# Start-up of layer 0: weight-tile and gain loads moved between DMA queues, the first weight tile split entirely on the Vector engine, and the first PE turns and warm-up matmuls reordered

A Trainium2 kernel in raw Bass, reviewed for correctness before it was run.

## The reference

~~~python
import jax, jax.numpy as jnp
from jax import lax
import numpy as np
D_MODEL = 1024
BATCH = 1
SEQ = 256
DEPTH = 2
HEAD_DIM = 64
N_HEADS = D_MODEL // HEAD_DIM
N_HEADS_MOBA = N_HEADS // 2
N_HEADS_DIL = N_HEADS - N_HEADS_MOBA
D_MOBA = N_HEADS_MOBA * HEAD_DIM
D_DIL = N_HEADS_DIL * HEAD_DIM
D_FF = 4 * D_MODEL
MOBA_BLOCK = 256
MOBA_TOPK = 3
MOBA_Q_BLOCK = 32
DILATED_CONFIGS = ((128, 1), (512, 4), (2048, 16))
DIL_Q_BLOCK = 64
ROPE_THETA = 10000.0
NORM_EPS = 1e-6
NEG_INF = -1e30
kernel_name = "hymba_moba_dilated_hybrid"
def rms_norm(x, g):
    xf = x.astype(jnp.float32)
    y = xf * lax.rsqrt(jnp.mean(xf * xf, axis=-1, keepdims=True) + NORM_EPS)
    return (y * g.astype(jnp.float32)).astype(x.dtype)
def rope_tables(seq):
    inv = 1.0 / (ROPE_THETA ** (jnp.arange(0, HEAD_DIM, 2, dtype=jnp.float32) / HEAD_DIM))
    ang = jnp.arange(seq, dtype=jnp.float32)[:, None] * inv[None, :]
    return jnp.cos(ang), jnp.sin(ang)
def apply_rope(x, cos, sin):
    x1, x2 = jnp.split(x.astype(jnp.float32), 2, axis=-1)
    out = jnp.concatenate([x1 * cos - x2 * sin, x2 * cos + x1 * sin], axis=-1)
    return out.astype(x.dtype)
def split_heads(t, n_heads):
    b, s, _ = t.shape
    return t.reshape(b, s, n_heads, HEAD_DIM).transpose(0, 2, 1, 3)
def merge_heads(t):
    b, h, s, hd = t.shape
    return t.transpose(0, 2, 1, 3).reshape(b, s, h * hd)
def moba_attention(q, k, v):
    b, h, s, hd = q.shape
    nb = -(-s // MOBA_BLOCK)
    pad = nb * MOBA_BLOCK - s
    k_blocks = jnp.pad(k, ((0, 0), (0, 0), (0, pad), (0, 0))).reshape(b, h, nb, MOBA_BLOCK, hd)
    v_blocks = jnp.pad(v, ((0, 0), (0, 0), (0, pad), (0, 0))).reshape(b, h, nb, MOBA_BLOCK, hd)
    k_mean = jnp.mean(k_blocks.astype(jnp.float32), axis=3)
    q_block_id = jnp.arange(s) // MOBA_BLOCK
    gate = jnp.einsum('bhsd,bhnd->bhsn', q.astype(jnp.float32), k_mean)
    past = jnp.arange(nb)[None, :] < q_block_id[:, None]
    gate = jnp.where(past, gate, NEG_INF)
    topk = min(MOBA_TOPK, nb)
    _, sel = lax.top_k(gate, topk)
    sel_valid = sel < q_block_id[:, None]
    gather_blocks = jax.vmap(jax.vmap(lambda blocks, idx: blocks[idx]))
    scale = HEAD_DIM ** -0.5
    def one_block(start):
        qb = lax.dynamic_slice_in_dim(q, start, MOBA_Q_BLOCK, axis=2)
        selb = lax.dynamic_slice_in_dim(sel, start, MOBA_Q_BLOCK, axis=2)
        validb = lax.dynamic_slice_in_dim(sel_valid, start, MOBA_Q_BLOCK, axis=2)
        t = start + jnp.arange(MOBA_Q_BLOCK)
        own = start // MOBA_BLOCK
        k_own = lax.dynamic_index_in_dim(k_blocks, own, axis=2, keepdims=False)
        v_own = lax.dynamic_index_in_dim(v_blocks, own, axis=2, keepdims=False)
        k_sel = gather_blocks(k_blocks, selb)
        v_sel = gather_blocks(v_blocks, selb)
        s_sel = jnp.einsum('bhqd,bhqkjd->bhqkj', qb, k_sel).astype(jnp.float32) * scale
        s_sel = jnp.where(validb[..., None], s_sel, NEG_INF).reshape(b, h, MOBA_Q_BLOCK, topk * MOBA_BLOCK)
        s_own = jnp.einsum('bhqd,bhjd->bhqj', qb, k_own).astype(jnp.float32) * scale
        own_pos = own * MOBA_BLOCK + jnp.arange(MOBA_BLOCK)
        s_own = jnp.where(own_pos[None, :] <= t[:, None], s_own, NEG_INF)
        p = jax.nn.softmax(jnp.concatenate([s_sel, s_own], axis=-1), axis=-1).astype(v.dtype)
        p_sel = p[..., :topk * MOBA_BLOCK].reshape(b, h, MOBA_Q_BLOCK, topk, MOBA_BLOCK)
        p_own = p[..., topk * MOBA_BLOCK:]
        return (jnp.einsum('bhqkj,bhqkjd->bhqd', p_sel, v_sel)
                + jnp.einsum('bhqj,bhjd->bhqd', p_own, v_own))
    starts = jnp.arange(s // MOBA_Q_BLOCK) * MOBA_Q_BLOCK
    out = lax.map(one_block, starts)
    return jnp.moveaxis(out, 0, 2).reshape(b, h, s, hd)
def dilated_attention(q, k, v):
    b, h, s, hd = q.shape
    scale = HEAD_DIM ** -0.5
    def one_block(start):
        qb = lax.dynamic_slice_in_dim(q, start, DIL_Q_BLOCK, axis=2)
        t = start + jnp.arange(DIL_Q_BLOCK)
        outs, lses = [], []
        for window, dilation in DILATED_CONFIGS:
            n_keys = window // dilation + 1
            idx = t[:, None] - dilation * jnp.arange(n_keys)[None, :]
            valid = idx >= 0
            idx = jnp.maximum(idx, 0)
            kg = jnp.take(k, idx, axis=2)
            vg = jnp.take(v, idx, axis=2)
            sc = jnp.einsum('bhqd,bhqnd->bhqn', qb, kg).astype(jnp.float32) * scale
            sc = jnp.where(valid, sc, NEG_INF)
            lse = jax.nn.logsumexp(sc, axis=-1)
            p = jnp.exp(sc - lse[..., None])
            outs.append(jnp.einsum('bhqn,bhqnd->bhqd', p, vg.astype(jnp.float32)))
            lses.append(lse)
        w = jax.nn.softmax(jnp.stack(lses, axis=0), axis=0)
        out = jnp.einsum('gbhq,gbhqd->bhqd', w, jnp.stack(outs, axis=0))
        return out.astype(v.dtype)
    starts = jnp.arange(s // DIL_Q_BLOCK) * DIL_Q_BLOCK
    out = lax.map(one_block, starts)
    return jnp.moveaxis(out, 0, 2).reshape(b, h, s, hd)
def hybrid_layer(x, attn_norm, w_in, moba_out_norm, dil_out_norm, w_out,
                 mlp_norm, w_up, w_down, cos, sin):
    h = rms_norm(x, attn_norm)
    proj = h @ w_in
    qa, ka, va, qd, kd, vd = jnp.split(
        proj, [D_MOBA, 2 * D_MOBA, 3 * D_MOBA, 3 * D_MOBA + D_DIL, 3 * D_MOBA + 2 * D_DIL], axis=-1)
    qa = apply_rope(split_heads(qa, N_HEADS_MOBA), cos, sin)
    ka = apply_rope(split_heads(ka, N_HEADS_MOBA), cos, sin)
    va = split_heads(va, N_HEADS_MOBA)
    qd = apply_rope(split_heads(qd, N_HEADS_DIL), cos, sin)
    kd = apply_rope(split_heads(kd, N_HEADS_DIL), cos, sin)
    vd = split_heads(vd, N_HEADS_DIL)
    out_a = rms_norm(merge_heads(moba_attention(qa, ka, va)), moba_out_norm)
    out_d = rms_norm(merge_heads(dilated_attention(qd, kd, vd)), dil_out_norm)
    x = x + jnp.concatenate([out_a, out_d], axis=-1) @ w_out
    h = rms_norm(x, mlp_norm)
    x = x + jnp.square(jax.nn.relu(h @ w_up)) @ w_down
    return x
def setup_inputs(seed: int = 0) -> dict:
    key = jax.random.key(seed)
    ks = jax.random.split(key, 10)
    f32 = jnp.float32
    return {
        "x": jax.random.normal(ks[0], (BATCH, SEQ, D_MODEL), f32),
        "attn_norm": 1.0 + 0.02 * jax.random.normal(ks[1], (DEPTH, D_MODEL), f32),
        "w_in": jax.random.normal(ks[2], (DEPTH, D_MODEL, 3 * D_MODEL), f32) * D_MODEL ** -0.5,
        "moba_out_norm": 1.0 + 0.02 * jax.random.normal(ks[3], (DEPTH, D_MOBA), f32),
        "dil_out_norm": 1.0 + 0.02 * jax.random.normal(ks[4], (DEPTH, D_DIL), f32),
        "w_out": jax.random.normal(ks[5], (DEPTH, D_MODEL, D_MODEL), f32) * (2 * D_MODEL) ** -0.5,
        "mlp_norm": 1.0 + 0.02 * jax.random.normal(ks[6], (DEPTH, D_MODEL), f32),
        "w_up": jax.random.normal(ks[7], (DEPTH, D_MODEL, D_FF), f32) * D_MODEL ** -0.5,
        "w_down": jax.random.normal(ks[8], (DEPTH, D_FF, D_MODEL), f32) * D_FF ** -0.5,
        "final_norm": 1.0 + 0.02 * jax.random.normal(ks[9], (D_MODEL,), f32),
    }
def reference(x, attn_norm, w_in, moba_out_norm, dil_out_norm, w_out,
              mlp_norm, w_up, w_down, final_norm):
    cos, sin = rope_tables(x.shape[1])
    for l in range(DEPTH):
        x = hybrid_layer(x, attn_norm[l], w_in[l], moba_out_norm[l], dil_out_norm[l], w_out[l],
                         mlp_norm[l], w_up[l], w_down[l], cos, sin)
    return rms_norm(x, final_norm)
_drawn_inputs = setup_inputs
def setup_inputs(seed=0):
    import zlib
    import numpy as np
    out = dict(_drawn_inputs(seed))
    spreads = {}
    factors = {}
    for name, (base, spread) in spreads.items():
        noise = np.random.default_rng([zlib.crc32(name.encode()), seed]).standard_normal(out[name].shape)
        drawn = base * np.exp(spread * noise) if base else spread * noise
        out[name] = __import__('jax').numpy.asarray(drawn.astype(out[name].dtype))
    for name, factor in factors.items():
        out[name] = (out[name] * factor).astype(out[name].dtype)
    return out
~~~

## The kernel before

This version passed the check below.

Parts that the change does not touch are left out, as marked.

~~~python
import math
import numpy as np
import concourse.bass as bass
from concourse import mybir
from contextlib import ExitStack
F32 = mybir.dt.float32
F32R = mybir.dt.float32r
BF16 = mybir.dt.bfloat16
ALU = mybir.AluOpType
ACT = mybir.ActivationFunctionType
P = 128
D_MODEL = 1024
SEQ = 256
DEPTH = 2
HEAD_DIM = 64
HALF = HEAD_DIM // 2
N_HEADS = D_MODEL // HEAD_DIM
SET_HEADS = N_HEADS // 2
D_SET = SET_HEADS * HEAD_DIM
D_FF = 4 * D_MODEL
SCALE = HEAD_DIM ** -0.5
DILATED_CONFIGS = ((128, 1), (512, 4), (2048, 16))
ROPE_THETA = 10000.0
NORM_EPS = 1e-6
NEG_INF = -1e30
TOK = SEQ // P
KT = D_MODEL // P
BANK = 512
CHUNK = 2048
UNIT = CHUNK // 2
RING = 4
UNITS_HELD = 2 * RING
GROUPS = 3 * D_MODEL // BANK
IN_CHUNKS = 2 * GROUPS
OUT_CHUNKS = D_MODEL * D_MODEL // (P * CHUNK)
ATT_UNITS = 2 * (IN_CHUNKS + OUT_CHUNKS)
UPS = D_FF // BANK * 2
CHUNKS = IN_CHUNKS + OUT_CHUNKS + 2 * UPS
UNITS = 2 * CHUNKS
FIRST_UP = IN_CHUNKS + OUT_CHUNKS
WARM_UP = 8
HI_AHEAD = 6
LO_AHEAD = 4
VISITS = CHUNKS // RING
MLP_TURNS = (UPS - 2) // 2
SPLIT_TURNS = MLP_TURNS - 1
GROUP_COLUMNS = [3, 4, 5, 0, 1, 2]
ROPE_GROUPS = {0: 0, 1: 1, 3: 2, 4: 3}
V_GROUPS = {2: 0, 5: 1}
QK_STEPS = [19, 21, 23, 25, 29, 31, 33, 35, 43, 44, 45, 46, 48, 49, 50, 51]
QK_AT = {s: h for h, s in enumerate(QK_STEPS)}
NORM_AT = {s + 1: h for s, h in QK_AT.items()}
TURN_GROUP = 4
TURN_GROUPS = 3 * N_HEADS // TURN_GROUP
TURN_RING = 3 * 4 // TURN_GROUP
PT_AT = {s + 3 + h // 12: h - h // 4 - 1 for s, h in QK_AT.items() if h % 4}
PV_AT = {29: (0, 1), 42: (2, 3), 50: (4, 5), 56: (6, 7)}
QUADS_AT = {19: 0, 29: 4, 42: 8, 48: 12}
SQUARES_LATE = {30: (0, 1), 43: (2, 3), 51: (4, 5), 57: (6, 7)}
LAST_PAIR = {p: pairs[-1] for pairs in PV_AT.values() for p in pairs}
CROSS_AT = [{36: ((4, 0),), 40: ((4, 1),)},
            {8: ((0, 0), (0, 1)), 13: ((1, 0),), 16: ((1, 1),), 36: ((4, 0),), 40: ((4, 1),)}]
SUM_AT = [{36: (4, 0), 40: (4, 1)},
          {8: (0, 0), 9: (0, 1), 14: (1, 0), 16: (1, 1), 36: (4, 0), 40: (4, 1)}]
APART = {(l, *half): n for n, (l, half) in enumerate((l, half) for l in range(DEPTH) for half in SUM_AT[l].values())}
ROPE_ROW = 9
ROPE_AT = {10: (0, 0), 14: (1, 0), 15: (0, 1), 18: (1, 1), 28: (3, 0), 32: (3, 1), 37: (4, 0), 41: (4, 1)}
ROPE_ORDER = {half: n for n, half in enumerate(ROPE_AT.values())}
V_AT = {8 * g + 4 * t + 4: (g, t) for g in V_GROUPS for t in range(TOK)}
TAIL = 56
STAT_D = 47
X_AT = {TAIL + n: n for n in range(2 * TOK)}
PAIRS = N_HEADS // 2
SET_PAIRS = PAIRS // 2
SET_ADDS = SET_PAIRS - 1
HI_LATE = {28: 3, 30: 2}
HI_AT = {s + HI_LATE.get(s, int(s % 8 in (0, 4))): s // 2 + HI_AHEAD for s in range(0, 2 * ATT_UNITS, 2)}
TR_X, TR_M, TRS = 0, KT, 2 * KT
ST_X, ST_D, ST_A, ST_M, STATS = 0, 1, 2, 3, 4
def hybrid_kernel(nc, x_d, w_in, w_out, w_up, w_down, final_g, gain_rows_d, ident_d, masks_d, rope_d,
                  out_d):
    ctx = ExitStack()
    with ctx:
        def sb(name, shape, dt=F32):
            return ctx.enter_context(nc.sbuf_tensor(name, [P, *shape], dt))
        def sem(name):
            return ctx.enter_context(nc.semaphore(name))
        raw = sb("raw", [RING, CHUNK])
        w_hi = sb("w_hi", [RING, CHUNK], F32R)
        w_lo = sb("w_lo", [RING, CHUNK], F32R)
        x = sb("x", [TOK, D_MODEL])
# ... lines 92 to 119 left out
        gain_rows = ctx.enter_context(nc.sbuf_tensor("gain_rows", [n_gains, P], F32))
# ... lines 121 to 130 left out
        psum = ctx.enter_context(nc.psum_tensor("psum", [P, 8, BANK], F32))
# ... lines 132 to 135 left out
        stat = o_bank[:, 0:TOK]
        x_banks, m_banks = banks[4:8], banks[0:4]
        up_banks = [psum[:, 4:6, :], psum[:, 6:8, :]]
        x_loaded = [sem(f"x_loaded{n}") for n in range(3)]
        masks_loaded = sem("masks_loaded")
        gains_loaded = sem("gains_loaded")
        rope_loaded = sem("rope_loaded")
        final_gain_loaded = sem("final_gain_loaded")
        powers_set = sem("powers_set")
        ones_set = sem("ones_set")
        gains_turned = sem("gains_turned")
        gains_kept = sem("gains_kept")
        raw_ready = [sem(f"raw_ready{n}") for n in range(RING)]
        tile_loaded = [sem(f"tile_loaded{n}") for n in range(3)]
        tiles_loaded = sem("tiles_loaded")
        tile_hi = sem("tile_hi")
        tile_split = sem("tile_split")
        ident_made = sem("ident_made")
        first_lo_half = sem("first_lo_half")
        first_ready = [sem(f"first_ready{n}") for n in range(2)]
        first_hi = sem("first_hi")
        hi_done = sem("hi_done")
        split_done = sem("split_done")
        weights_used = sem("weights_used")
        half_done = sem("half_done")
        x_updated = sem("x_updated")
        x_mid = sem("x_mid")
        x_d_added = sem("x_d_added")
        turned = sem("turned")
# ... lines 165 to 202 left out
        x_v = x_d[0].rearrange("(t p) n -> p t n", p=P)
        in_v = w_in.rearrange("l (k p) n -> l p k n", p=P)
        out_v = w_out.rearrange("l (k p) n -> l p k n", p=P)
        up_v = w_up.rearrange("l (k p) n -> l p k n", p=P)
# ... lines 207 to 214 left out
        def qk_half(l, g, hg):
            return l * 8 + ROPE_ORDER[g, hg]
        def as_loaded(part):
            return part.rearrange("p (n i c) -> p n i c", i=2, c=HALF)
        def halves_apart(unit):
            return unit.rearrange("p (i n c) -> p n i c", i=2, c=HALF)
        def tile_apart(w, k):
            part = slice(k // 2 % 2 * UNIT, (k // 2 % 2 + 1) * UNIT)
            return halves_apart(w[:, k // 4, part])[:, k % 2 * SET_HEADS:(k % 2 + 1) * SET_HEADS, :, :]
        def turns_heads(c):
            return isinstance(c, int) and c < IN_CHUNKS and c // 2 in ROPE_GROUPS
        def turn_blocks(j):
            first = j % TURN_RING * TURN_GROUP
# ... lines 228 to 232 left out
        def buffer_left(l, g, hg):
            return max(qk_half(l_, *half) + 1 for l_ in range(l + 1) for half in ROPE_ORDER
                       if half[1] == hg and qk_half(l_, *half) < qk_half(l, g, hg))
        def score_bank(h):
            return banks[(1, 2, 4, 5)[h % 4]]
# ... lines 238 to 243 left out
        def o_gain(p):
            column = p + (2 * KT + SET_PAIRS if p < SET_PAIRS else 2 * KT - SET_PAIRS)
            return gains[:, column:column + 1]
        def visit(l, c):
            return l * (16 * VISITS) + 16 * (c // RING + 1)
        def wait_all(eng, constant, *others):
            values = [eng.compute_val(value) for _, value in others]
            eng.wait_ge(*constant)
            for (other, _), value in zip(others, values):
                eng.wait_ge(other, value)
        @block.sync
        def _(sp):
            sp.dma_start(x[:, :, 0:SEQ], x_v[:, :, 0:SEQ]).then_inc(x_loaded[0], 16)
            sp.dma_start(x[:, :, SEQ:BANK], x_v[:, :, SEQ:BANK]).then_inc(x_loaded[1], 16)
            def load(l, c, slot, src, k, after_first=False):
                pool_too = [(first_lo_half, l)] if after_first and l > 0 else []
                wait_all(sp, (split_done, UNITS_HELD), (split_done, l * UNITS + c * 2 + 2), *pool_too)
                sp.dma_start(raw[:, slot, :].rearrange("p (k n) -> p k n", k=k), src)\
                    .then_inc(raw_ready[slot], 16)
            def at(view, l):
                return view[bass.ds(l, 1)].rearrange("a p k n -> p (a k) n")
            for l in range(DEPTH):
                cols = slice(GROUP_COLUMNS[0] * BANK, (GROUP_COLUMNS[0] + 1) * BANK)
                if l == 0:
                    for k in range(2, 4):
                        part = slice(k * BANK, (k + 1) * BANK)
                        sp.dma_start(raw[:, 0, part].rearrange("p (k n) -> p k n", k=1),
                                     at(in_v[:, :, k:k + 1, cols], l)).then_inc((tile_loaded[2], raw_ready[0])[k - 2], 16)
                    sp.dma_start(x[:, :, BANK:D_MODEL], x_v[:, :, BANK:D_MODEL]).then_inc(x_loaded[2], 16)
                    for half in range(2):
                        k = 4 + 2 * half
                        sp.dma_start(raw[:, 1, half * UNIT:(half + 1) * UNIT].rearrange("p (k n) -> p k n", k=2),
                                     at(in_v[:, :, k:k + 2, cols], l))\
                            .then_inc((tiles_loaded, raw_ready[1])[half], 16)
                else:
                    wait_all(sp, (split_done, UNITS_HELD), (split_done, l * UNITS + 2))
                    sp.dma_start(raw[:, 0, 0:BANK].rearrange("p (k n) -> p k n", k=1),
                                 at(in_v[:, :, 0:1, cols], l)).then_inc(first_ready[0], 16)
                    sp.dma_start(raw[:, 0, BANK:UNIT].rearrange("p (k n) -> p k n", k=1),
                                 at(in_v[:, :, 1:2, cols], l)).then_inc(first_ready[1], 16)
                    sp.dma_start(raw[:, 0, UNIT:CHUNK].rearrange("p (k n) -> p k n", k=2),
                                 at(in_v[:, :, 2:4, cols], l)).then_inc(raw_ready[0], 16)
                for c in range(2 if l == 0 else 1, IN_CHUNKS):
                    cols = GROUP_COLUMNS[c // 2] * BANK
                    load(l, c, c % RING, at(in_v[:, :, 4 * (c % 2):4 * (c % 2) + 4, cols:cols + BANK], l), 4,
                         after_first=c == RING)
                    if l == 0 and c == RING - 1:
                        sp.dma_start(rope_tab[:, :, :], rope_d).then_inc(rope_loaded, 16)
                        sp.dma_start(masks[:, :, :], masks_d).then_inc(masks_loaded, 16)
                for n in range(OUT_CHUNKS):
                    c = IN_CHUNKS + n
                    k = 2 * ((n + 2) % OUT_CHUNKS)
                    load(l, c, c % RING, at(out_v[:, :, k:k + 2, :], l), 2)
                def load_up(l, c, i, slot):
                    src = up_v[bass.ds(l, 1), :, :, bass.ds(i * SEQ, SEQ)]
# ... lines 299 to 302 left out
                load_up(l, FIRST_UP, 0, FIRST_UP % RING)
                with sp.Fori(0, MLP_TURNS) as j:
                    c = j * 4 + (FIRST_UP + 1)
                    load_up(l, c, j * 2 + 1, 1)
# ... lines 307 to 311 left out
                load_down(l, CHUNKS - 1, UPS - 1, 3)
            sp.dma_start(final_gain[:, :], final_g.rearrange("(a n) -> a n", a=1).broadcast_to([P, D_MODEL]))\
                .then_inc(final_gain_loaded, 16)
            def store(t, n):
                cols = slice(n * BANK, (n + 1) * BANK)
                sp.dma_start(out_d[0][t * P:(t + 1) * P, cols], x[:, t, cols]).then_inc(out_written, 16)
            sp.wait_ge(final_by_act, 1)
            store(0, 1)
            sp.wait_ge(final_by_dve, 1)
            store(0, 0)
            sp.wait_ge(final_by_dve, 2)
            store(1, 0)
            sp.wait_ge(out_written, 16 * 4)
        @block.gpsimd
        def _(pool):
# ... lines 327 to 340 left out
            def rope_sum(l, g, hg):
                j, n = ROPE_GROUPS[g], qk_half(l, g, hg)
                pool.wait_ge(rope_terms, n + 1)
                if l > 0 or j > 1:
                    pool.wait_ge(scored, l * N_HEADS + (4 * hg + 4 if j > 1 else 4 * hg + 4 - SET_HEADS))
                dst = (q_t, k_t)[j % 2][:, hg, :, :]
                a, b = (r[:, n % 2, :].rearrange("p (i t) -> p i t", i=2) for r in (rope_a, rope_b))
                pool.tensor_tensor(dst[:, 0, :], a[:, 0, :], b[:, 1, :], ALU.subtract)
                pool.tensor_tensor(dst[:, 1, :], a[:, 1, :], b[:, 0, :], ALU.add).then_inc(rope_done, 1)
            def add_squares(l, p):
# ... lines 351 to 353 left out
                if before > 0:
                    pool.wait_ge(o_sums_added, before)
                if n == 1 and before > 0:
                    pool.wait_ge(o_summed, l * 2 + st)
                pool.tensor_tensor(o_sum[:, :], o_sq[:, 0, :] if n == 1 else o_sum[:, :], o_sq[:, n % 2, :],
                                   ALU.add).then_inc(o_sums_added, 1)
            for l in range(DEPTH):
                if l > 0:
                    pool.wait_ge(hi_done, l * UNITS + 1)
                    pool.tensor_tensor(tile_apart(w_lo, 1), as_loaded(raw[:, 0, BANK:UNIT]),
                                       tile_apart(w_hi, 1).bitcast(F32), ALU.subtract)\
                        .then_inc(first_lo_half, 1)
                inverse_rms(l, ST_X)
# ... lines 367 to 371 left out
                add_squares(l, 3)
                inverse_rms(l, ST_D)
                for p in range(SET_PAIRS + 1, PAIRS):
                    add_squares(l, p)
                inverse_rms(l, ST_A)
                inverse_rms(l, ST_M)
            for t in range(TOK):
                pool.wait_ge(mean_done, DEPTH * STATS + t + 1)
                pool.tensor_tensor(rstd[:, ST_X, t:t + 1], means[:, ST_X, t:t + 1], powers[:, 0, t:t + 1],
                                   ALU.pow).then_inc(rstd_done, 1)
        @block.scalar
        def _(act):
            for k in range(2):
                cols = slice(GROUP_COLUMNS[0] * BANK, (GROUP_COLUMNS[0] + 1) * BANK)
                act.dma_start(raw[:, 0, k * BANK:(k + 1) * BANK], w_in[0, k * P:(k + 1) * P, cols])\
                    .then_inc(tile_loaded[k], 16)
                if k == 0:
                    act.dma_start(gain_rows[:, :], gain_rows_d).then_inc(gains_loaded, 16)
            act.wait_ge(powers_set, 3)
            act.activation(squares[:, 0, 0:TOK], powers[:, 0, :], ACT.Copy).then_inc(summed, 1)
            act.sem_inc(p_copied, 1)
            act.sem_inc(exp_done, 2)
            def hi(l, c, slot, half, seen=None):
                if seen is not None:
                    act.wait_ge(raw_ready[slot], seen)
                act.wait_ge(weights_used, l * UNITS + c * 2 + (half + 1))
                part = slice(half * UNIT, (half + 1) * UNIT)
                dst, src = w_hi[:, slot, part], raw[:, slot, part]
                if turns_heads(c):
                    dst, src = halves_apart(dst), as_loaded(src)
                act.copy(dst, src).then_inc(hi_done, 1)
            def turned_to_hi(l, n, tile, dst, gain):
                act.wait_ge(turned, l * TRS + n + 1)
# ... lines 405 to 418 left out
                                          accum_out=sums[:, n, t:t + 1])
                last.then_inc(summed, 1)
            for l in range(DEPTH):
                def x_to_hi(l, k):
                    turned_to_hi(l, TR_X + k, turned_tile(x_banks, k), xt[:, k, 0, :], k)
                def tile_to_hi(k, loaded):
                    act.wait_ge(*loaded)
                    part = slice(k % 4 * BANK, (k % 4 + 1) * BANK)
                    act.copy(tile_apart(w_hi, k), as_loaded(raw[:, k // 4, part]))\
                        .then_inc(hi_done if k % 2 else tile_hi, 1)
                if l == 0:
                    act.wait_ge(weights_used, UNITS_HELD)
                    for k in range(4):
                        tile_to_hi(k, (*[(sem_, 16) for sem_ in tile_loaded], (raw_ready[0], 16))[k])
                        x_to_hi(l, k)
                    tile_to_hi(4, (tiles_loaded, 16))
                    x_to_hi(l, 4)
                    x_to_hi(l, 5)
                    tile_to_hi(5, (tiles_loaded, 16))
                    x_to_hi(l, 6)
                    x_to_hi(l, 7)
                else:
                    act.wait_ge(weights_used, l * UNITS + 1)
                    act.wait_ge(first_ready[0], l * 16)
                    act.copy(tile_apart(w_hi, 0), as_loaded(raw[:, 0, 0:BANK])).then_inc(first_hi, 1)
                    act.wait_ge(first_ready[1], l * 16)
                    act.copy(tile_apart(w_hi, 1), as_loaded(raw[:, 0, BANK:UNIT])).then_inc(hi_done, 1)
                    for k in range(4):
                        x_to_hi(l, k)
                for u in range(3 if l == 0 else 1, HI_AHEAD):
                    hi(l, u // 2, u // 2 % RING, u % 2, visit(l, u // 2))
                    if l > 0 and u == 2:
                        for k in range(4, KT):
                            x_to_hi(l, k)
                square_sums(l, ST_X)
                for s in range(2 * ATT_UNITS):
                    if s in V_AT:
                        g, t = V_AT[s]
                        if t == 0:
                            act.wait_ge(half_done, half_group(l, g))
                        else:
                            act.wait_ge(weights_used, used(l, 4 * g + 3))
                        act.wait_ge(rstd_done, l * STATS + ST_X + 1)
                        act.activation(v[:, V_GROUPS[g], t, :], group_bank(g, t)[:, :], ACT.Copy,
                                       scale=rstd[:, ST_X, t:t + 1]).then_inc(v_done, 1)
                    for g, hg in CROSS_AT[l].get(s, ()):
                        if g > 0 and hg == 0:
                            act.wait_ge(half_done, half_group(l, g))
                        else:
                            act.wait_ge(weights_used, used(l, 4 * g + 3))
                        if hg + l > 0 or g > 0:
# ... lines 470 to 543 left out
        def _(dve):
            dve.sem_inc(split_done, UNITS_HELD)
            dve.sem_inc(x_updated, 2 * TOK)
            def lo(l, c, slot, half):
                dve.wait_ge(hi_done, l * UNITS + c * 2 + (half + 1))
                part = slice(half * UNIT, (half + 1) * UNIT)
                lo_t, src, hi_t = w_lo[:, slot, part], raw[:, slot, part], w_hi[:, slot, part].bitcast(F32)
# ... lines 551 to 569 left out
            def norm(l, h):
# ... lines 571 to 573 left out
                for t in range(TOK):
                    part = probs[:, h % 4, 0:P] if t == 0 else probs[:, h % 4, P:3 * P]
                    last = dve.tensor_scalar(part, part, row_inv[:, t, h:h + 1], None, ALU.mult)
                last.then_inc(normed, 1)
            def add_to_x(bank, t, n, stat, done):
                part = x[:, t, n * BANK:(n + 1) * BANK]
                dve.scalar_tensor_tensor(out=part, in0=bank[:, :], scalar=rstd[:, stat, t:t + 1], in1=part,
                                         op0=ALU.mult, op1=ALU.add).then_inc(done, 1)
            def scale_rope(l):
# ... lines 583 to 592 left out
            def rope_products(l, g, hg):
# ... lines 594 to 597 left out
                if (l, g, hg) in APART:
                    dve.wait_ge(acc_summed, APART[l, g, hg] + 1)
                    raw_qk = qk_raw[:, hg, :, :]
                else:
                    early = hg == 0 and g > 0
                    dve.wait_ge(*((half_done, half_group(l, g)) if early else (weights_used, used(l, 4 * g + 3))))
                    if g == 3:
                        raw_qk = group_bank(g, hg)[:, :].rearrange("p (i t) -> p i t", i=2)
                    else:
                        raw_qk = qk_banks(g, hg)[:, :, 0:SEQ]
                a, b = (r[:, n % 2, :].rearrange("p (i t) -> p i t", i=2) for r in (rope_a, rope_b))
# ... lines 609 to 611 left out
            def first_lo(l):
                dve.wait_ge(first_hi, l)
                dve.tensor_tensor(tile_apart(w_lo, 0), as_loaded(raw[:, 0, 0:BANK]),
                                  tile_apart(w_hi, 0).bitcast(F32), ALU.subtract).then_inc(split_done, 1)
            dve.memset(squares[:, 1, 0:BANK], 1.0).then_inc(ones_set, 1)
            dve.wait_ge(gains_turned, 1)
            dve.tensor_copy(gains[:, :], banks[7][:, 0:layer_gains]).then_inc(gains_done, 1)
            def keep_gains():
                dve.tensor_copy(gains_all[:, 0:n_gains], banks[7][:, 0:n_gains])
                dve.tensor_copy(gains_all[:, n_gains:n_gains + layer_gains], banks[7][:, 0:layer_gains])\
                    .then_inc(gains_kept, 1)
            for l in range(DEPTH):
                def tile_to_lo(k):
                    dve.wait_ge(*((hi_done, k // 2 + 1) if k % 2 else (tile_hi, k // 2 + 1)))
                    part = slice(k % 4 * BANK, (k % 4 + 1) * BANK)
                    dve.tensor_tensor(tile_apart(w_lo, k), as_loaded(raw[:, k // 4, part]),
                                      tile_apart(w_hi, k).bitcast(F32), ALU.subtract)\
                        .then_inc(split_done if k % 2 else tile_split, 1)
                def x_lo(k):
                    x_to_lo(l, TR_X, x_banks, k, 0)
                if l == 0:
                    dve.wait_ge(gains_done, 1)
                    for k in range(4):
                        tile_to_lo(k)
                        x_lo(k)
                        if k == 0:
                            keep_gains()
                    tile_to_lo(4)
                    x_lo(4)
                    x_lo(5)
                    tile_to_lo(5)
                    x_lo(6)
                    x_lo(7)
                else:
                    lo(l, 0, 0, 1)
                    lo(l, 1, 1, 0)
                    for k in range(4, KT):
                        x_lo(k)
                lo(l, 1, 1, 1)
                for s in range(2 * ATT_UNITS):
# ... lines 652 to 672 left out
                    if s in ROPE_AT:
                        rope_products(l, *ROPE_AT[s])
                    if s % 2 == 1 and u < 2 * FIRST_UP + 1:
                        lo(l, u // 2, u // 2 % RING, u % 2)
                    if s in PV_AT:
# ... lines 678 to 741 left out
                if l + 1 < DEPTH:
                    for n in range(2):
                        for t in range(TOK):
                            if (n, t) == (1, 1):
                                for k in range(4):
                                    x_to_lo(l + 1, TR_X, x_banks, k, 0)
                                dve.wait_ge(weights_used, used(l, UNITS - 1))
                            else:
                                dve.wait_ge(acc_mlp_done, l * 3 + 2 * n + t + 1)
                            add_to_x(acc_d[t][n], t, n, ST_M, x_updated)
            def last_update(t, n):
                l = DEPTH - 1
                if (t, n) == (1, 1):
                    dve.wait_ge(weights_used, used(l, UNITS - 1))
                else:
                    dve.wait_ge(acc_mlp_done, l * 3 + 2 * t + n + 1)
                add_to_x(acc_d[t][n], t, n, ST_M, x_updated)
# ... lines 759 to 780 left out
            final_mean(1)
            gain_and_norm(0)
            gain_and_norm(1)
        @block.tensor
        def _(pe):
            pe.sem_inc(weights_used, UNITS_HELD)
            pe.sem_inc(p_turned, TURN_RING)
            pe.sem_inc(pv_done, 4)
            pe.wait_ge(ones_set, 1)
            def warm_up(n):
                for _ in range(n):
                    pe.matmul(banks[6][:, :], squares[:, 1, 0:P], squares[:, 1, 0:BANK], start=True, stop=True)
            warm_up(8)
            pe.wait_ge(ident_made, 1)
            def unit_ready(l, c, half):
                pe.wait_ge(split_done, l * UNITS + c * 2 + (half + 1 + UNITS_HELD))
            def three(out, s_hi, s_lo, m_hi, m_lo, first, last):
                pe.matmul(out, s_hi, m_hi, start=first, stop=False)
                pe.matmul(out, s_hi, m_lo, start=False, stop=False)
                return pe.matmul(out, s_lo, m_hi, start=False, stop=last)
            def turn(out, src, k):
                for t in range(TOK):
                    last = pe.transpose(out[:, t * P:(t + 1) * P], src[:, t, k * P:(k + 1) * P], ident[:, :])
                return last
            def turn_x(tiles, ks):
                for k in ks:
                    turn(turned_tile(tiles, k), x, k).then_inc(turned, 1)
# ... lines 808 to 810 left out
            def with_both(g, k, slot, hg, i, first):
                return pe.matmul(qk_banks(g, hg)[:, i, :], feature_tile(w_hi, k, slot, hg, i),
                                 xt[:, k, :, :].rearrange("p a b -> p (a b)"), start=first, stop=False)
            def with_lo(g, k, slot, hg, i):
# ... lines 815 to 820 left out
                    last = with_lo(g, k, slot, hg, i)
                return last
            def half_in_one_bank(hg, i, k, slot):
                out = group_bank(3, hg)[:, i * SEQ:(i + 1) * SEQ]
                return three(out, feature_tile(w_hi, k, slot, hg, i), feature_tile(w_lo, k, slot, hg, i),
                             xt[:, k, 0, :], xt[:, k, 1, :], k == 0, k == KT - 1)
            def together(g, k, slot, hg, i):
                return three(qk_banks(g, hg)[:, i, 0:SEQ], feature_tile(w_hi, k, slot, hg, i),
                             feature_tile(w_lo, k, slot, hg, i), xt[:, k, 0, :], xt[:, k, 1, :], k == 0, k == KT - 1)
            def first_project_in(k):
                slot = k // 4
                tiles = [(hg, i) for hg in range(2) for i in range(2)]
                pe.wait_ge((tile_hi, hi_done)[k % 2], k // 2 + 1)
                pe.wait_ge(turned_hi, k + 1)
                for hg, i in tiles:
                    pe.matmul(qk_banks(0, hg)[:, i, 0:SEQ], feature_tile(w_hi, k, slot, hg, i), xt[:, k, 0, :],
                              start=k == 0, stop=False)
                if k % 2 == 0:
                    pe.wait_ge(tile_split, k // 2 + 1)
                else:
                    unit_ready(0, k // 4, k // 2 % 2)
                for hg, i in tiles:
                    pe.matmul(qk_banks(0, hg)[:, i, 0:SEQ], feature_tile(w_lo, k, slot, hg, i), xt[:, k, 0, :],
                              start=False, stop=False)
                pe.wait_ge(turned_lo, k + 1)
                for hg, i in tiles:
                    last = pe.matmul(qk_banks(0, hg)[:, i, 0:SEQ], feature_tile(w_hi, k, slot, hg, i),
                                     xt[:, k, 1, :], start=False, stop=False)
                if k % 2 == 1:
                    last.then_inc(weights_used, 1)
            def project_in(l, s):
# ... lines 852 to 855 left out
                half, j = s % 8 // 4, s % 4
                if half == 0 and g == 3 and j < 2:
                    unit_ready(l, 2 * g + j, 1)
                elif half == 0 and g != 3:
                    unit_ready(l, 2 * g + j // 2, j % 2)
                if j == 0:
                    if g == 1 and half == 1:
                        pe.wait_ge(rope_scaled, l + 1)
                    elif g == 2:
# ... lines 865 to 872 left out
                if g == 3:
                    for n in range(4):
                        k = j % 2 * 4 + n
                        last = half_in_one_bank(half, j // 2, k, (2 * g + j % 2) % RING)
                        if half == 1 and j >= 2 and n % 2 == 1:
                            last.then_inc(weights_used, 1)
                    if half == 0 and j == 3:
                        last.then_inc(half_done, 1)
                    return
                slot = (2 * g + j // 2) % RING
                for k in (2 * j, 2 * j + 1):
                    if g in V_GROUPS:
                        cols = slice((k % 4) * BANK, (k % 4 + 1) * BANK)
                        tok = slice(half * P, (half + 1) * P)
                        last = three(group_bank(g, half)[:, :], xt[:, k, 0, tok], xt[:, k, 1, tok],
                                     w_hi[:, slot, cols], w_lo[:, slot, cols], k == 0, k == KT - 1)
                    elif (l, g, half) in APART:
                        last = both_tiles(g, k, slot, half)
# ... lines 891 to 993 left out
            def up_row(l, c, slot, b, k):
                if k % 4 == 0:
                    unit_ready(l, c, k // 4)
                cols = [slice(k * SEQ + f * P, k * SEQ + (f + 1) * P) for f in range(2)]
                for f in range(2):
                    pe.matmul(up_banks[b][:, f, :], w_hi[:, slot, cols[f]],
                              xt[:, k, :, :].rearrange("p a b -> p (a b)"), start=k == 0, stop=False)
                for f in range(2):
                    last = pe.matmul(up_banks[b][:, f, SEQ:2 * SEQ], w_lo[:, slot, cols[f]], xt[:, k, 0, :],
                                     start=False, stop=k == KT - 1)
                if k % 4 == 3:
# ... lines 1005 to 1008 left out
            def down(l, i, c, slot, b, first=False, last=False):
                pe.wait_ge(h_split, l * UPS + i + 1)
                if last:
                    unit_ready(l, c, 1)
                    for step in range(2 * TOK):
                        n, t = divmod(step, TOK) if l + 1 < DEPTH else (step % 2, step // 2)
                        if step == 2 * TOK - 1 and l + 1 < DEPTH:
                            pe.wait_ge(x_updated, l * 4 + 6)
                            turn_x(x_banks, range(4))
                        for j in range(2):
                            cols = slice(j * UNIT + n * BANK, j * UNIT + (n + 1) * BANK)
                            tok = slice(t * P, (t + 1) * P)
                            mm = three(acc_d[t][n][:, :], h_hi[:, b, j, tok], h_lo[:, b, j, tok],
                                       w_hi[:, slot, cols], w_lo[:, slot, cols], False, j == 1)
                        if step < 2 * TOK - 1:
                            mm.then_inc(acc_mlp_done, 1)
                    mm.then_inc(weights_used, 2)
                    return
                for j in range(2):
                    unit_ready(l, c, j)
                    for t in range(TOK):
                        for n in range(2):
                            cols = slice(j * UNIT + n * BANK, j * UNIT + (n + 1) * BANK)
                            tok = slice(t * P, (t + 1) * P)
                            mm = three(acc_d[t][n][:, :], h_hi[:, b, j, tok], h_lo[:, b, j, tok],
                                       w_hi[:, slot, cols], w_lo[:, slot, cols], first and j == 0, False)
                    mm.then_inc(weights_used, 1)
            for l in range(DEPTH):
                for s in range(4 * IN_CHUNKS):
                    if s == 0 and l == 0:
                        pe.wait_ge(x_loaded[0], 16)
                        turn_x(x_banks, range(1))
                        pe.wait_ge(gains_loaded, 16)
                        pe.transpose(banks[7][:, 0:n_gains], gain_rows[:, :], ident[0:n_gains, 0:n_gains])\
                            .then_inc(gains_turned, 1)
                        turn_x(x_banks, range(1, 2))
                        warm_up(1)
                    if s == 1 and l == 0:
                        pe.wait_ge(x_loaded[1], 16)
                        turn_x(x_banks, range(2, 3))
                        pe.wait_ge(gains_kept, 1)
                        turn_x(x_banks, range(3, 4))
                    if s == (3 if l == 0 else 2):
                        pe.wait_ge(x_loaded[2], 16)
                        pe.wait_ge(x_updated, l * 4 + 4)
                        pe.wait_ge(turned_lo, l * TRS + TR_X + 4)
                        turn_x(x_banks, range(4, KT))
                    project_in(l, s)
                    attention(l, s)
                for t in range(TOK):
                    for n in range(2):
                        if t == 0:
                            pe.wait_ge(v_done, l * 4 + 2 + n + 1)
                        else:
                            pe.wait_ge(masked, l * N_HEADS + SET_HEADS + 4 + n + 1)
                        for k in range(4):
# ... lines 1065 to 1095 left out
                for k in range(4):
                    if k == 2:
                        pe.wait_ge(x_mid, l * 4 + 2)
                        turn_x(m_banks, range(4))
                    project_out(l, acc_a, 4 + k, u0 + k, 1, 1, k == 0, k == 3).then_inc(weights_used, 1)
                for k in range(KT):
# ... lines 1102 to 1116 left out
def shape_constants():
# ... lines 1118 to 1121 left out
    rope = np.ascontiguousarray(np.tile(rope, (P // HALF, 1, 1)))
# ... lines 1123 to 1128 left out
_INS = ["x", "w_in", "w_out", "w_up", "w_down", "final_norm"]
def kernel(**inputs):
# ... lines 1131 to 1140 left out
    args = [nc.dram_tensor(n, a.shape, _mybir.dt.from_np(a.dtype), kind="ExternalInput").ap()
            for n, a in arrays.items()]
    args.append(nc.dram_tensor("out", (1, SEQ, D_MODEL), _mybir.dt.float32, kind="ExternalOutput").ap())
# ... lines 1144 to 1147 left out
~~~

## The change

The change shortens the time before the first projection matmul of layer 0. The gain rows go first on the Sync queue, and all four tiles of the first weight chunk come through the Scalar queue. The gains are transposed before x. The Vector engine makes the rounded high part of weight tile 0 itself under a new semaphore, so the Scalar engine can start at once on the turned x tiles. Keeping the gains and turning x tile 3 each move one step later, and fewer warm-up matmuls run.

~~~diff
--- before.py
+++ after.py
@@ -37,9 +37,8 @@
 UPS = D_FF // BANK * 2
 CHUNKS = IN_CHUNKS + OUT_CHUNKS + 2 * UPS
 UNITS = 2 * CHUNKS
 FIRST_UP = IN_CHUNKS + OUT_CHUNKS
-WARM_UP = 8
 HI_AHEAD = 6
 LO_AHEAD = 4
 VISITS = CHUNKS // RING
 MLP_TURNS = (UPS - 2) // 2
@@ -148,8 +147,9 @@
         raw_ready = [sem(f"raw_ready{n}") for n in range(RING)]
         tile_loaded = [sem(f"tile_loaded{n}") for n in range(3)]
         tiles_loaded = sem("tiles_loaded")
         tile_hi = sem("tile_hi")
+        first_tile_hi = sem("first_tile_hi")
         tile_split = sem("tile_split")
         ident_made = sem("ident_made")
         first_lo_half = sem("first_lo_half")
         first_ready = [sem(f"first_ready{n}") for n in range(2)]
@@ -252,8 +252,9 @@
             for (other, _), value in zip(others, values):
                 eng.wait_ge(other, value)
         @block.sync
         def _(sp):
+            sp.dma_start(gain_rows[:, :], gain_rows_d).then_inc(gains_loaded, 16)
             sp.dma_start(x[:, :, 0:SEQ], x_v[:, :, 0:SEQ]).then_inc(x_loaded[0], 16)
             sp.dma_start(x[:, :, SEQ:BANK], x_v[:, :, SEQ:BANK]).then_inc(x_loaded[1], 16)
             def load(l, c, slot, src, k, after_first=False):
                 pool_too = [(first_lo_half, l)] if after_first and l > 0 else []
@@ -264,12 +265,8 @@
                 return view[bass.ds(l, 1)].rearrange("a p k n -> p (a k) n")
             for l in range(DEPTH):
                 cols = slice(GROUP_COLUMNS[0] * BANK, (GROUP_COLUMNS[0] + 1) * BANK)
                 if l == 0:
-                    for k in range(2, 4):
-                        part = slice(k * BANK, (k + 1) * BANK)
-                        sp.dma_start(raw[:, 0, part].rearrange("p (k n) -> p k n", k=1),
-                                     at(in_v[:, :, k:k + 1, cols], l)).then_inc((tile_loaded[2], raw_ready[0])[k - 2], 16)
                     sp.dma_start(x[:, :, BANK:D_MODEL], x_v[:, :, BANK:D_MODEL]).then_inc(x_loaded[2], 16)
                     for half in range(2):
                         k = 4 + 2 * half
                         sp.dma_start(raw[:, 1, half * UNIT:(half + 1) * UNIT].rearrange("p (k n) -> p k n", k=2),
@@ -380,14 +377,12 @@
                 pool.tensor_tensor(rstd[:, ST_X, t:t + 1], means[:, ST_X, t:t + 1], powers[:, 0, t:t + 1],
                                    ALU.pow).then_inc(rstd_done, 1)
         @block.scalar
         def _(act):
-            for k in range(2):
+            for k in range(4):
                 cols = slice(GROUP_COLUMNS[0] * BANK, (GROUP_COLUMNS[0] + 1) * BANK)
                 act.dma_start(raw[:, 0, k * BANK:(k + 1) * BANK], w_in[0, k * P:(k + 1) * P, cols])\
-                    .then_inc(tile_loaded[k], 16)
-                if k == 0:
-                    act.dma_start(gain_rows[:, :], gain_rows_d).then_inc(gains_loaded, 16)
+                    .then_inc((*tile_loaded, raw_ready[0])[k], 16)
             act.wait_ge(powers_set, 3)
             act.activation(squares[:, 0, 0:TOK], powers[:, 0, :], ACT.Copy).then_inc(summed, 1)
             act.sem_inc(p_copied, 1)
             act.sem_inc(exp_done, 2)
@@ -427,10 +422,13 @@
                     act.copy(tile_apart(w_hi, k), as_loaded(raw[:, k // 4, part]))\
                         .then_inc(hi_done if k % 2 else tile_hi, 1)
                 if l == 0:
                     act.wait_ge(weights_used, UNITS_HELD)
-                    for k in range(4):
-                        tile_to_hi(k, (*[(sem_, 16) for sem_ in tile_loaded], (raw_ready[0], 16))[k])
+                    x_to_hi(l, 0)
+                    x_to_hi(l, 1)
+                    tile_to_hi(1, (tile_loaded[1], 16))
+                    for k in (2, 3):
+                        tile_to_hi(k, (tile_loaded[2], 16) if k == 2 else (raw_ready[0], 16))
                         x_to_hi(l, k)
                     tile_to_hi(4, (tiles_loaded, 16))
                     x_to_hi(l, 4)
                     x_to_hi(l, 5)
@@ -621,21 +619,23 @@
                 dve.tensor_copy(gains_all[:, n_gains:n_gains + layer_gains], banks[7][:, 0:layer_gains])\
                     .then_inc(gains_kept, 1)
             for l in range(DEPTH):
                 def tile_to_lo(k):
-                    dve.wait_ge(*((hi_done, k // 2 + 1) if k % 2 else (tile_hi, k // 2 + 1)))
+                    dve.wait_ge(*((hi_done, k // 2 + 1) if k % 2 else (tile_hi, k // 2) if k else (first_tile_hi, 1)))
                     part = slice(k % 4 * BANK, (k % 4 + 1) * BANK)
                     dve.tensor_tensor(tile_apart(w_lo, k), as_loaded(raw[:, k // 4, part]),
                                       tile_apart(w_hi, k).bitcast(F32), ALU.subtract)\
                         .then_inc(split_done if k % 2 else tile_split, 1)
                 def x_lo(k):
                     x_to_lo(l, TR_X, x_banks, k, 0)
                 if l == 0:
                     dve.wait_ge(gains_done, 1)
+                    dve.wait_ge(tile_loaded[0], 16)
+                    dve.tensor_copy(tile_apart(w_hi, 0), as_loaded(raw[:, 0, 0:BANK])).then_inc(first_tile_hi, 1)
                     for k in range(4):
                         tile_to_lo(k)
                         x_lo(k)
-                        if k == 0:
+                        if k == 1:
                             keep_gains()
                     tile_to_lo(4)
                     x_lo(4)
                     x_lo(5)
@@ -789,9 +789,9 @@
             pe.wait_ge(ones_set, 1)
             def warm_up(n):
                 for _ in range(n):
                     pe.matmul(banks[6][:, :], squares[:, 1, 0:P], squares[:, 1, 0:BANK], start=True, stop=True)
-            warm_up(8)
+            warm_up(6)
             pe.wait_ge(ident_made, 1)
             def unit_ready(l, c, half):
                 pe.wait_ge(split_done, l * UNITS + c * 2 + (half + 1 + UNITS_HELD))
             def three(out, s_hi, s_lo, m_hi, m_lo, first, last):
@@ -829,9 +829,9 @@
                              feature_tile(w_lo, k, slot, hg, i), xt[:, k, 0, :], xt[:, k, 1, :], k == 0, k == KT - 1)
             def first_project_in(k):
                 slot = k // 4
                 tiles = [(hg, i) for hg in range(2) for i in range(2)]
-                pe.wait_ge((tile_hi, hi_done)[k % 2], k // 2 + 1)
+                pe.wait_ge(*((hi_done, k // 2 + 1) if k % 2 else (tile_hi, k // 2) if k else (first_tile_hi, 1)))
                 pe.wait_ge(turned_hi, k + 1)
                 for hg, i in tiles:
                     pe.matmul(qk_banks(0, hg)[:, i, 0:SEQ], feature_tile(w_hi, k, slot, hg, i), xt[:, k, 0, :],
                               start=k == 0, stop=False)
@@ -1035,18 +1035,19 @@
                     mm.then_inc(weights_used, 1)
             for l in range(DEPTH):
                 for s in range(4 * IN_CHUNKS):
                     if s == 0 and l == 0:
-                        pe.wait_ge(x_loaded[0], 16)
-                        turn_x(x_banks, range(1))
                         pe.wait_ge(gains_loaded, 16)
                         pe.transpose(banks[7][:, 0:n_gains], gain_rows[:, :], ident[0:n_gains, 0:n_gains])\
                             .then_inc(gains_turned, 1)
-                        turn_x(x_banks, range(1, 2))
+                        warm_up(1)
+                        pe.wait_ge(x_loaded[0], 16)
+                        turn_x(x_banks, range(2))
                         warm_up(1)
                     if s == 1 and l == 0:
                         pe.wait_ge(x_loaded[1], 16)
                         turn_x(x_banks, range(2, 3))
+                    if s == 2 and l == 0:
                         pe.wait_ge(gains_kept, 1)
                         turn_x(x_banks, range(3, 4))
                     if s == (3 if l == 0 else 2):
                         pe.wait_ge(x_loaded[2], 16)
~~~

## The check

The check is the build for the chip, then a run in the instruction-level simulator with its race detector on. The run must end, and the outputs must be finite and agree with the reference within bounds. The ways it can end:

A. it passes
B. a data race: two accesses to the same memory (SBUF, PSUM or DRAM) that nothing orders, a PSUM bank conflict among them
C. a semaphore race: a wait that different increments can meet, or an increment or clear that is not ordered with a wait and can change what the wait sees
D. deadlock or hang: instructions wait on each other for ever, whether the build finds the cycle, the simulator stops, or the run times out
E. NaN or inf turns up in an output or on the way
F. wrong values: finite, but they differ from the reference by more than the check allows
G. a read of memory that was never written or still holds another tile's data, or an access out of bounds
H. the build refuses the kernel: no space, an operand or instruction that the hardware rules do not allow, or a check of the builder such as low-precision accumulation
I. the chip stops the program with an error

## The review, before the run

The change touches only the first steps of layer 0, so the main risks are a lost ordering, a count that is off by one, or a cycle between PE, ACT and DVE.

**`w_hi` tile 0 (new writer).** DVE waits `tile_loaded[0]` at 16, copies, and increments `first_tile_hi`.
- `tile_to_lo(0)` and `first_project_in(0)` both wait `(first_tile_hi, 1)`, so the same-engine read-after-write also has a semaphore.
- `hi_done >= 1` no longer implies that tile 0 is rounded. The visible layer-0 waiters at that value are `tile_to_lo(1)` and `first_project_in(1)`. The first reads tile 1 only. The second follows `first_project_in(0)` on PE.
- The next writer of the region is ACT's `hi` for chunk 4. It waits `weights_used` at 9, which follows PE's read.
- Tiles 0 and 1 interleave in one unit: columns 0–255 and 512–767 against 256–511 and 768–1023. The bytes are disjoint. The old code already wrote tile 1 while DVE read tile 0, so the detector accepts this.

**`tile_hi` counts.** ACT now increments it for k=2 and k=4 only. The waits are `k // 2`, giving 1 and 2. `hi_done` still gets 1, 2, 3 from tiles 1, 3, 5. `tile_split` and `split_done` are unchanged.

**`raw` slot 0.** All four tiles come from the ACT queue, with semaphores `(*tile_loaded, raw_ready[0])[k]`.
- Each tile is waited for by the engine that rounds it.
- The Sync load of chunk 4 waits `split_done >= 10`, which needs the low parts of tiles 1 and 3. DVE's earlier reads and ACT's copies precede those.
- `raw_ready[0]` now takes its first 16 from the ACT queue and later ones from Sync. The second increment can only follow the wait for the first, so no wait can be met by the wrong one.

**Gains and `banks[7]`.** PE waits `gains_loaded` and transposes. DVE copies and increments `gains_done`; `keep_gains` reads the bank again after `x_lo(1)`. PE overwrites `banks[7]` with x tile 3 only after `gains_kept`. Tiles 0, 1 and 2 and the warm-ups use other banks: that wait, and `turned_lo` at 4 before tiles 4–7, imply tile k lies in bank 4 + k % 4. ACT's first `x_to_hi` cannot have relied on `turned` for the gains, because the old order turned tile 0 before them.

**Warm-up.** `banks[6]` is written by PE alone until tile 2 is turned. The `squares[:, 1]` reads still precede that turn, and ACT's later square sums come after `x_to_hi(7)`.

**Cycle check.**
- PE turns tiles 0 and 1 before any projection, so ACT's `x_to_hi(0)`, `x_to_hi(1)`, `tile_to_hi(1)` run freely.
- DVE then does high 0, low 0, x-low 0, low 1, x-low 1 and `keep_gains`.
- At s=2 PE waits `gains_kept`, whose chain needs only turns 0 and 1, then turns tile 3.
- At s=3 it waits `turned_lo` at 4, satisfied by `x_lo(3)` after that turn.

**Least trusted place.** The body of `project_in` that maps s to k is not shown. If s=1 ran `first_project_in(3)`, PE would wait for `turned_hi` 4 before turning tile 3, and hang. Two tiles at every step is impossible: s=2 would need tiles 4 and 5, which were always turned at s=3 in layer 0, so the old kernel would have hung. One tile per step fits the old placement and the new one: k=2 needs tile 2, turned at s=1, and k=3 runs after the turn at s=2.

**Build and numerics.** DVE `tensor_copy` uses the same [128, 8, 2, 32] views as the `tensor_tensor` that already writes F32R into `w_lo`. The low part subtracts the high part actually stored, so any rounding difference is compensated. The direct `w_in[0, k*P:(k+1)*P, cols]` slice matches `in_v`. `WARM_UP` had no visible use, since the calls passed literals.

Chances: A 0.87, B 0.03, C 0.02, D 0.04, E 0.005, F 0.01, G 0.005, H 0.015, I 0.005.

Forecast: A

## The result

The version passed the check. It also gave the right result on a Trainium2 chip.

## An earlier try

An earlier version of this change failed with a semaphore race:

~~~text
SemaphoreRace: Activation (I-493) increments semaphore 119:tile_hi from 1 to 2 and is not ordered after DVE (I-1435)'s wait for it >= 1, which can be met by DVE (I-1433) (incremented it to 1) and also by this update: on hardware the wait may pass after either.
~~~

From that version to this one:

~~~diff
--- before.py
+++ after.py
@@ -142,18 +142,19 @@
         final_gain_loaded = sem("final_gain_loaded")
         powers_set = sem("powers_set")
         ones_set = sem("ones_set")
         gains_turned = sem("gains_turned")
         gains_kept = sem("gains_kept")
         raw_ready = [sem(f"raw_ready{n}") for n in range(RING)]
         tile_loaded = [sem(f"tile_loaded{n}") for n in range(3)]
         tiles_loaded = sem("tiles_loaded")
         tile_hi = sem("tile_hi")
+        first_tile_hi = sem("first_tile_hi")
         tile_split = sem("tile_split")
         ident_made = sem("ident_made")
         first_lo_half = sem("first_lo_half")
         first_ready = [sem(f"first_ready{n}") for n in range(2)]
         first_hi = sem("first_hi")
         hi_done = sem("hi_done")
         split_done = sem("split_done")
         weights_used = sem("weights_used")
         half_done = sem("half_done")
@@ -613,29 +614,29 @@
             dve.memset(squares[:, 1, 0:BANK], 1.0).then_inc(ones_set, 1)
             dve.wait_ge(gains_turned, 1)
             dve.tensor_copy(gains[:, :], banks[7][:, 0:layer_gains]).then_inc(gains_done, 1)
             def keep_gains():
                 dve.tensor_copy(gains_all[:, 0:n_gains], banks[7][:, 0:n_gains])
                 dve.tensor_copy(gains_all[:, n_gains:n_gains + layer_gains], banks[7][:, 0:layer_gains])\
                     .then_inc(gains_kept, 1)
             for l in range(DEPTH):
                 def tile_to_lo(k):
-                    dve.wait_ge(*((hi_done, k // 2 + 1) if k % 2 else (tile_hi, k // 2 + 1)))
+                    dve.wait_ge(*((hi_done, k // 2 + 1) if k % 2 else (tile_hi, k // 2) if k else (first_tile_hi, 1)))
                     part = slice(k % 4 * BANK, (k % 4 + 1) * BANK)
                     dve.tensor_tensor(tile_apart(w_lo, k), as_loaded(raw[:, k // 4, part]),
                                       tile_apart(w_hi, k).bitcast(F32), ALU.subtract)\
                         .then_inc(split_done if k % 2 else tile_split, 1)
                 def x_lo(k):
                     x_to_lo(l, TR_X, x_banks, k, 0)
                 if l == 0:
                     dve.wait_ge(gains_done, 1)
                     dve.wait_ge(tile_loaded[0], 16)
-                    dve.tensor_copy(tile_apart(w_hi, 0), as_loaded(raw[:, 0, 0:BANK])).then_inc(tile_hi, 1)
+                    dve.tensor_copy(tile_apart(w_hi, 0), as_loaded(raw[:, 0, 0:BANK])).then_inc(first_tile_hi, 1)
                     for k in range(4):
                         tile_to_lo(k)
                         x_lo(k)
                         if k == 1:
                             keep_gains()
                     tile_to_lo(4)
                     x_lo(4)
                     x_lo(5)
                     tile_to_lo(5)
@@ -823,19 +824,19 @@
                 out = group_bank(3, hg)[:, i * SEQ:(i + 1) * SEQ]
                 return three(out, feature_tile(w_hi, k, slot, hg, i), feature_tile(w_lo, k, slot, hg, i),
                              xt[:, k, 0, :], xt[:, k, 1, :], k == 0, k == KT - 1)
             def together(g, k, slot, hg, i):
                 return three(qk_banks(g, hg)[:, i, 0:SEQ], feature_tile(w_hi, k, slot, hg, i),
                              feature_tile(w_lo, k, slot, hg, i), xt[:, k, 0, :], xt[:, k, 1, :], k == 0, k == KT - 1)
             def first_project_in(k):
                 slot = k // 4
                 tiles = [(hg, i) for hg in range(2) for i in range(2)]
-                pe.wait_ge((tile_hi, hi_done)[k % 2], k // 2 + 1)
+                pe.wait_ge(*((hi_done, k // 2 + 1) if k % 2 else (tile_hi, k // 2) if k else (first_tile_hi, 1)))
                 pe.wait_ge(turned_hi, k + 1)
                 for hg, i in tiles:
                     pe.matmul(qk_banks(0, hg)[:, i, 0:SEQ], feature_tile(w_hi, k, slot, hg, i), xt[:, k, 0, :],
                               start=k == 0, stop=False)
                 if k % 2 == 0:
                     pe.wait_ge(tile_split, k // 2 + 1)
                 else:
                     unit_ready(0, k // 4, k // 2 % 2)
                 for hg, i in tiles:
~~~

## Which parts matter

Each of these was run through the same check:

- the change without its part at lines 256 to 271 (from `sp.dma_start(x[:, :, 0:SEQ], x_v[:, :, 0:SEQ]).then_inc(x_loaded[0], 1`) of the kernel before: failed with a data race ("RaceCondition: Single-core race (core 0) / WRITE(raw) without proper synchronization with prior op WRITE(raw) that updates tile_loaded2 to 16, but this WRITE only waited on tile_loaded2 >= 0. Both are SDMA packets (numbered per (queue, engine) ring, over the whole run, in the order their producers registered them): prior is packets on HWDGE queue of SP (qSPDynamicHW) engines 0,1,2,3,4,5,6,7,8,9,10,11,12,13,14,15 (#2 on engine 0); current is packets on HWDGE queue of Activation (qActDynamicHW) engines 0,1,2,3,4,5,6,7,8,9,10,11,12,13,14,15 (#2 on engine 0)")
- the change without its part at lines 384 to 625 (from `for k in range(2):`) of the kernel before: failed with a data race ("RaceCondition: Single-core race (core 0) / WRITE(gain_rows) without proper synchronization with prior op WRITE(gain_rows) that updates gains_loaded to 16, but this WRITE only waited on gains_loaded >= 0. Both are SDMA packets (numbered per (queue, engine) ring, over the whole run, in the order their producers registered them): prior is packets on HWDGE queue of SP (qSPDynamicHW) engines 0,1,2,3,4,5,6,7,8,9,10,11,12,13,14,15 (#0 on engine 0); current is packets on HWDGE queue of Activation (qActDynamicHW) engines 0,1,2,3,4,5,6,7,8,9,10,11,12,13,14,15 (#1 ")
- the change without its part at lines 634 to 637 (from `for k in range(4):`) of the kernel before: deadlocked ("DeadlockException: Deadlock detected! / simulate(): machine quiescent with 36 timeline(s) still parked — deadlock: /   core 0 I-1433: parked on SemWait { wait: SyncWait { sync_type: semaphore, id: 120, ant_name: Some("first_tile_hi"), wait_mode: sem_ge_imm, wait_value: Some(1), wait_reg: None }, receive_overhead_ns: 7 }")

## Why

The change gives tile 0 of layer 0 a new producer and moves three loads (weight tiles 2 and 3, and the gain rows) to other queues. What matters is that the writes to each buffer stay ordered and each wait can be met only by the increment it means.

**The high part of weight tile 0.** DVE now makes it with `dve.tensor_copy(tile_apart(w_hi, 0), as_loaded(raw[:, 0, 0:BANK])).then_inc(first_tile_hi, 1)`. Both consumers, `tile_to_lo(0)` on DVE and `first_project_in(0)` on PE, wait `(first_tile_hi, 1)`. ACT is left with two `tile_hi` increments, for tiles 2 and 4, and the waits `(tile_hi, k // 2)` ask for 1 and 2.

The earlier try shows the slip. There DVE incremented `tile_hi` for tile 0 and ACT incremented it for tiles 2 and 4. Values 1, 2, 3 matched waits for 1, 2, 3, so the totals were right. However, ACT's increment was not ordered after DVE's wait for >= 1, so that wait "can be met by DVE (I-1433) (incremented it to 1) and also by this update". The separate semaphore removes this, since one in-order engine now makes every `tile_hi` increment.

The increment itself is also needed. In the run without the part at lines 634 to 637 an instruction stayed parked on `first_tile_hi` >= 1. In code order the waits for tile 0 come first on DVE's tile loop and in PE's first projection. Nothing later supplies the value, so this is a missing increment and not a cycle.

**Loads of `raw` slot 0.** ACT issues all four tiles with `.then_inc((*tile_loaded, raw_ready[0])[k], 16)`, and Sync no longer loads tiles 2 and 3 in layer 0. With the Sync part left out, both queues wrote the same bytes and the detector reported the write on `raw` that had "only waited on tile_loaded2 >= 0". Sync's reuse of the slot for chunk 4 waits `split_done` >= 4·2+2 = 10. The count starts at 8, and the low parts of tiles 1 and 3 add two. The second of these follows DVE's reads of tiles 0 to 3, and ACT's copies before them through `hi_done` and `tile_hi`.

**`gain_rows`.** It moved from ACT to the head of the Sync queue. With the ACT and DVE part left out, both queues wrote it and the run failed on `gain_rows`.

**Reuse of `w_hi` tile 0.** ACT's `hi` for chunk 4, first half, waits `weights_used` >= 9. That count also starts at 8, and PE adds its first after `first_project_in(1)`. PE had already waited `first_tile_hi` and `tile_split`, so DVE's write and read are finished.

**`banks[7]`.** DVE reads the gains there a second time in `keep_gains()`, now after `x_lo(1)`. PE still has `pe.wait_ge(gains_kept, 1)` directly before turning tile 3. Without that wait, tile 3 could replace the gains while DVE reads them (not run). `gains_kept` needs x tiles 0 and 1, which PE turns at s=0, so the later position closes no cycle.

**What is not settled.** The new PE turn order, the moved `keep_gains`, the turn of tile 3 at s=2 and the shorter warm-up were not removed one by one. The pass shows that together they are ordered and end. It does not show which of them are needed, nor how much time they save.

## On a chip

The result states that this version also gave the right result on a Trainium2 chip, so its output in that run is not in doubt. A simulator pass alone would leave open how VectorE's copy rounds to float32r on silicon, where ScalarE's copy did it before; by the code the low part subtracts whatever high part was stored. Nothing shown gives the time gained on the chip.

## The review in hindsight

The review was right. The step that decided it was the pairing of `tile_hi` and `first_tile_hi`: both tile-0 consumers wait the new semaphore, and ACT's increments for tiles 2 and 4 meet waits of 1 and 2. The check that `hi_done` >= 1 no longer covers tile 0 was also needed. Its worry about a hang in the mapping from s to tile was narrowed by an argument from where the old kernel turned tiles 4 to 7. That argument rules out two tiles at every step but not an uneven mapping; the run, which ended, settled it.

There is one gap. Under "`tile_hi` counts" it named ACT's increments for k=2 and k=4, which was right, but it used them only to match values. The earlier try would have passed a check of values alone, with increments 1, 2, 3 against waits 1, 2, 3, and still failed on a semaphore race. The conclusion left undrawn is that every `tile_hi` increment now comes from ACT in program order, so no wait can be met by another engine. The review asked that question for `raw_ready[0]` but not for `tile_hi`, where it was decisive.

## What to carry to other kernels

When one step of a sequence moves to another engine, matching totals on the shared semaphore are not enough. Ask whether the other engine's increment can meet the same wait first, and give the moved step its own semaphore if nothing orders them. When a load moves to another queue, check that the old issue is gone: the Trainium skill's page "DMA: Bandwidth & Descriptors" says the completion semaphore is the ordering a kernel author has between DMAs, and both runs that kept an old issue failed with a write-write race.
